# A change to a kernel

A Trainium2 kernel in Tile. Each change is traced through the code before it is run; then its result is given, and at the end why.

## The inputs

From the reference program:

~~~python
D_MODEL = 1024
BATCH = 1
SEQ = 1024
DEPTH = 2
HEAD_DIM = 64
D_MIX = D_MODEL
HA = (D_MIX // 2) // (2 * HEAD_DIM)
HB = (D_MIX // 4) // HEAD_DIM
HC = (D_MIX // 4) // HEAD_DIM
WA = HA * 2 * HEAD_DIM
WB = HB * HEAD_DIM
WC = HC * HEAD_DIM
ROT_DIM = HEAD_DIM // 4
ROPE_THETA = 500000.0
Q_BLOCK = 128
LN_EPS = 1e-5
SUBLN_EPS = 1e-5
DEEPNORM_ALPHA = (2 * DEPTH) ** 0.25
DEEPNORM_BETA = (8 * DEPTH) ** -0.25
SPLIT_SIZES = (WA, WA, WA, WA, WB, WB, WB, HB, WB, WC, WC, WC, WC)
VALUE_SEGMENTS = (2, 6, 11)
D_IN = sum(SPLIT_SIZES)
SPLIT_POINTS = tuple(int(v) for v in np.cumsum(SPLIT_SIZES)[:-1])
kernel_name = 'hybrid_diff_fox_stickbreak_heads'
_drawn_inputs = setup_inputs
def setup_inputs(seed: int = 0) -> dict:
    key = jax.random.key(seed)
    ks = jax.random.split(key, 13)
    x = jax.random.normal(ks[0], (BATCH, SEQ, D_MODEL), jnp.float32)
    ln_in_g = 1.0 + 0.02 * jax.random.normal(ks[1], (D_MODEL,), jnp.float32)
    ln_in_b = 0.02 * jax.random.normal(ks[2], (D_MODEL,), jnp.float32)
    col_scale = jnp.concatenate([
        jnp.full((n,), DEEPNORM_BETA if i in VALUE_SEGMENTS else 1.0, jnp.float32)
        for i, n in enumerate(SPLIT_SIZES)])
    w_in = (jax.random.normal(ks[3], (DEPTH, D_MODEL, D_IN), jnp.float32)
            * (D_MODEL ** -0.5) * col_scale)
    b_forget = 1.0 + 0.1 * jax.random.normal(ks[4], (DEPTH, HB), jnp.float32)
    lambda_q1 = 0.1 * jax.random.normal(ks[5], (DEPTH, HEAD_DIM), jnp.float32)
    lambda_k1 = 0.1 * jax.random.normal(ks[6], (DEPTH, HEAD_DIM), jnp.float32)
    lambda_q2 = 0.1 * jax.random.normal(ks[7], (DEPTH, HEAD_DIM), jnp.float32)
    lambda_k2 = 0.1 * jax.random.normal(ks[8], (DEPTH, HEAD_DIM), jnp.float32)
    subln_g = 1.0 + 0.02 * jax.random.normal(ks[9], (DEPTH, 2 * HEAD_DIM), jnp.float32)
    w_out = (jax.random.normal(ks[10], (DEPTH, D_MIX, D_MODEL), jnp.float32)
             * (D_MIX ** -0.5) * DEEPNORM_BETA)
    ln_g = 1.0 + 0.02 * jax.random.normal(ks[11], (DEPTH, D_MODEL), jnp.float32)
    ln_b = 0.02 * jax.random.normal(ks[12], (DEPTH, D_MODEL), jnp.float32)
    return {'x': x, 'ln_in_g': ln_in_g, 'ln_in_b': ln_in_b, 'w_in': w_in,
            'b_forget': b_forget, 'lambda_q1': lambda_q1, 'lambda_k1': lambda_k1,
            'lambda_q2': lambda_q2, 'lambda_k2': lambda_k2, 'subln_g': subln_g,
            'w_out': w_out, 'ln_g': ln_g, 'ln_b': ln_b}
def setup_inputs(seed=0):
    import zlib
    import numpy as np
    out = dict(_drawn_inputs(seed))
    spreads = {}
    factors = {'b_forget': 64.0,
     'lambda_q1': 5.308,
     'lambda_q2': 3.882,
     'lambda_k2': 5.603,
     'subln_g': 8.0}
    for name, (base, spread) in spreads.items():
        noise = np.random.default_rng([zlib.crc32(name.encode()), seed]).standard_normal(out[name].shape)
        drawn = base * np.exp(spread * noise) if base else spread * noise
        out[name] = __import__('jax').numpy.asarray(drawn.astype(out[name].dtype))
    for name, factor in factors.items():
        out[name] = (out[name] * factor).astype(out[name].dtype)
    return out
~~~

## The kernel

This version passes the check below.

~~~python
import math
from contextlib import ExitStack
import concourse.bass as bass
import concourse.tile as tile
from concourse import mybir
from concourse._compat import with_exitstack
F32 = mybir.dt.float32
F32R = mybir.dt.float32r
AF = mybir.ActivationFunctionType
ALU = mybir.AluOpType
PSUM = bass.MemoryType.PSUM
DRAM = bass.MemoryType.DRAM
P = 128
D = 1024
S = 1024
NB = S // P
NK = D // P
DEPTH = 2
HALF = 512
EPS = 1e-5
ALPHA = (2 * DEPTH) ** 0.25
QSCALE = 0.125
AQ, AK, AV, AG = 0, 512, 1024, 1536
BQ, BK, BV, BF, BG = 2048, 2304, 2560, 2816, 2820
CQ, CK, CV, CG = 3076, 3332, 3588, 3844
def f32(ap):
    return ap.bitcast(F32)
def row_pieces(n):
    cut = {640: 384, 768: 384, 896: 512, 1024: 512}.get(n, n)
    return [(0, cut)] + ([(cut, n)] if cut < n else [])
@with_exitstack
def tile_trunk(ctx, tc, x, ln_in_g, ln_in_b, w_in, b_forget, lambda_q1, lambda_k1, lambda_q2,
               lambda_k2, subln_g, w_out, ln_g, ln_b, c_ident, c_mask, c_tri, c_rope, out):
    nc = tc.nc
    const = ctx.enter_context(tc.tile_pool(name="const", bufs=1))
    sb = ctx.enter_context(tc.tile_pool(name="sb", bufs=1))
    tiny = ctx.enter_context(tc.tile_pool(name="tiny", bufs=3))
    ps = ctx.enter_context(tc.tile_pool(name="ps", bufs=1, space=PSUM))
    dr = ctx.enter_context(tc.tile_pool(name="dr", bufs=1, space=DRAM))
    bufs = {"hT": 4, "K": 4, "Q1": 8, "Q2": 4, "e": 4, "wT": 2, "v": 2, "praw": 2, "y": 2, "gate": 1,
            "ou": 2, "wraw": 3, "whi": 5, "wlo": 5, "xy": 1, "yp": 1, "cs": 1}
    pbufs = {"acc": 2, "S": 4, "T": 2}
    def big(tag, name, shape=(P, S), dt=F32):
        return sb.tile(list(shape), dt, tag=tag, name=name, bufs=bufs[tag])
    def bank(tag, name, shape=(P, HALF)):
        return ps.tile(list(shape), F32, tag=tag, name=name, bufs=pbufs[tag])
    ident = const.tile([P, P], F32, name="ident")
    mask = const.tile([P, D + P], F32, name="mask")
    mhalf = const.tile([P, 4], F32, name="mhalf")
    h_dram = [dr.tile([S, D], F32, name=f"h_dram{l}") for l in range(DEPTH)]
    y_dram = [dr.tile([D, S], F32, name=f"y_dram{l}") for l in range(DEPTH)]
    c_dram = [dr.tile([NB * 4, P], F32, name=f"c_dram{l}") for l in range(DEPTH)]
    def load_gb(g_row, b_row, key):
        gt, bt = big("praw", f"lng_{key}"), big("praw", f"lnb_{key}")
        nc.sync.dma_start(gt, g_row.partition_broadcast(P))
        nc.sync.dma_start(bt, b_row.partition_broadcast(P))
        return gt, bt
    def norm_block(r, gt, bt, key, on_act=False):
        mv = tiny.tile([P, 2], F32, tag="mv", name=f"mv_{key}")
        if on_act:
            junk = big("Q1", f"junk_{key}", (P, HALF))
            sm = tiny.tile([P, 4], F32, tag="sm", name=f"sm_{key}")
            for a in range(2):
                nc.scalar.activation(junk, r[:, a * HALF:(a + 1) * HALF], AF.Copy, accum_out=sm[:, a:a + 1])
            nc.vector.tensor_scalar(mv[:, 0:1], sm[:, 0:1], sm[:, 1:2], 1.0 / D, ALU.add, ALU.mult)
            nc.vector.tensor_scalar(mv[:, 1:2], mv[:, 0:1], -1.0, None, ALU.mult)
            for a in range(2):
                nc.scalar.activation(junk, r[:, a * HALF:(a + 1) * HALF], AF.Square, bias=mv[:, 1:2],
                                     accum_out=sm[:, 2 + a:3 + a])
            nc.vector.tensor_tensor(mv[:, 1:2], sm[:, 2:3], sm[:, 3:4], ALU.add)
            nc.vector.tensor_scalar(mv[:, 1:2], mv[:, 1:2], 1.0 / D, None, ALU.mult)
        else:
            st = tiny.tile([P, 2, 6], F32, tag="st", name=f"st_{key}")
            for a in range(2):
                nc.vector.bn_stats(st[:, a, :], r[:, a * HALF:(a + 1) * HALF])
            nc.vector.bn_aggr(mv, st)
        rs = tiny.tile([P, 1], F32, tag="rs", name=f"rs_{key}")
        nc.gpsimd.tensor_scalar(rs, mv[:, 1:2], EPS, None, ALU.add)
        nc.gpsimd.tensor_tensor(rs, rs, mhalf[:, 0:1], ALU.pow)
        nc.vector.scalar_tensor_tensor(r, r, mv[:, 0:1], gt, ALU.subtract, ALU.mult)
        nc.vector.scalar_tensor_tensor(r, r, rs, bt, ALU.mult, ALU.add)
        return r
    def new_ht(key):
        return [[big("hT", f"hT_{key}_{a}_{b}", (P, NK, HALF), F32R) for b in range(2)] for a in range(2)]
    def spread(h, blk, hts, key):
        half, c = divmod(blk, 4)
        hi, lo = hts[half]
        cols = slice(c * P, (c + 1) * P)
        for n in range(2):
            t = bank("T", f"ht_ps_{key}_{n}")
            for k in range(4):
                m = (4 * n + k) * P
                nc.tensor.transpose(out=t[:, k * P:(k + 1) * P], in_=h[:, m:m + P], identity=ident)
            t3 = t.rearrange("p (k s) -> p k s", k=4)
            hs = hi[:, 4 * n:4 * n + 4, cols]
            nc.scalar.copy(hs, t3)
            nc.vector.tensor_tensor(lo[:, 4 * n:4 * n + 4, cols], t3, f32(hs), ALU.subtract)
    def split_w(raw, shape, key, lo_engine=None):
        hi, lo = big("whi", f"whi_{key}", shape, F32R), big("wlo", f"wlo_{key}", shape, F32R)
        nc.scalar.copy(hi, raw)
        (lo_engine or nc.gpsimd).tensor_tensor(lo, raw, f32(hi), ALU.subtract)
        return hi, lo
    def load_w(layer, col, n, key, lo_engine=None):
        kn = 4 if n == P else 2
        res = []
        for k in range(0, NK, kn):
            raw = big("wraw", f"wr_{key}_{k}", (P, kn, n))
            src = w_in[layer, k * P:(k + kn) * P, col:col + n].rearrange("(k p) c -> p k c", p=P)
            nc.sync.dma_start(raw, src)
            hi, lo = split_w(raw, (P, kn, n), f"{key}_{k}", lo_engine)
            res += [(hi[:, j, :], lo[:, j, :]) for j in range(kn)]
        return res
    def proj_cols(hts, w, evac, key):
        for half in range(2):
            hhi, hlo = hts[half]
            acc = bank("acc", f"acc_{key}_{half}")
            for k in range(NK):
                whi, wlo = w[k]
                nc.tensor.matmul(acc, lhsT=whi, rhs=hhi[:, k, :], start=k == 0, stop=False)
                nc.tensor.matmul(acc, lhsT=whi, rhs=hlo[:, k, :], start=False, stop=False)
                nc.tensor.matmul(acc, lhsT=wlo, rhs=hhi[:, k, :], start=False, stop=k == NK - 1)
            evac(half, acc)
    def proj_rows(hts, ws, n, evac, key):
        for blk in range(NB):
            hhi, hlo = hts[blk // 4]
            c = slice((blk % 4) * P, (blk % 4 + 1) * P)
            acc = bank("acc", f"acr_{key}_{blk}")
            for k in range(NK):
                whi, wlo = ws[k]
                nc.tensor.matmul(acc[:, :n], lhsT=hhi[:, k, c], rhs=whi, start=k == 0, stop=False)
                nc.tensor.matmul(acc[:, :n], lhsT=hhi[:, k, c], rhs=wlo, start=False, stop=False)
                nc.tensor.matmul(acc[:, :n], lhsT=hlo[:, k, c], rhs=whi, start=False, stop=k == NK - 1)
            evac(blk, acc)
    def split_rows(src, dst, cols, scale):
        for s in range(2):
            a, b = slice(64 * s, 64 * s + 64), slice(64 - 64 * s, 128 - 64 * s)
            hi = dst[s][a, cols]
            nc.scalar.activation(hi, src[a], AF.Copy, scale=scale)
            if scale == 1.0:
                nc.vector.tensor_tensor(dst[s][b, cols], src[a], f32(hi), ALU.subtract)
            else:
                nc.vector.scalar_tensor_tensor(dst[s][b, cols], src[a], scale, f32(hi), ALU.mult, ALU.subtract)
    def swapped(q1, key):
        res = [[None, None], [None, None]]
        for half in range(2):
            for s in range(2):
                q2 = big("Q2", f"Q2_{key}_{s}_{half}", (P, HALF), F32R)
                nc.sync.dma_start(f32(q2)[0:64], f32(q1[s][half])[64:128])
                nc.sync.dma_start(f32(q2)[64:128], f32(q1[s][half])[0:64])
                res[s][half] = q2
        return res
    def proj_gate(layer, hts, col, y, key):
        w = load_w(layer, col, P, f"g{key}")
        def evac(half, acc):
            cs = slice(half * HALF, (half + 1) * HALF)
            g = big("gate", f"gate_{key}_{half}", (P, HALF))
            nc.scalar.activation(g, acc, AF.Silu)
            nc.vector.tensor_tensor(y[:, cs], y[:, cs], g, ALU.mult)
        proj_cols(hts, w, evac, f"g{key}")
    def proj_v(layer, hts, col, n, key, fx=None, ws=None):
        v = big("v", f"v_{key}", (P, NB, 256))
        ws = ws or load_w(layer, col, n, f"v{key}")
        def evac(blk, acc):
            nc.vector.tensor_copy(v[:, blk, :], acc[:, :256])
            if fx is not None:
                x_t, bias = fx
                nc.vector.tensor_tensor(x_t[:, blk * 4:blk * 4 + 4], acc[:, 256:260], bias, ALU.add)
        proj_rows(hts, ws, n, evac, f"v{key}")
        return v
    def proj_heads(layer, hts, col, is_q, key, rope=None):
        scale = QSCALE if is_q else 1.0
        res = [[None, None], [None, None]] if is_q else [None, None]
        raw = big("praw", f"praw_{key}") if rope is not None else None
        def dest(half):
            if is_q:
                for s in range(2):
                    res[s][half] = big("Q1", f"Q1_{key}_{s}_{half}", (P, HALF), F32R)
                return [res[s][half] for s in range(2)], slice(0, HALF)
            if half == 0:
                for s in range(2):
                    res[s] = big("K", f"K_{key}_{s}", (P, S), F32R)
            return res, slice(half * HALF, (half + 1) * HALF)
        def evac(half, acc):
            if rope is None:
                d, cs = dest(half)
                split_rows(acc, d, cs, scale)
                return
            hs = slice(half * HALF, (half + 1) * HALF)
            nc.scalar.activation(raw[:, hs], acc, AF.Copy, scale=scale)
            xy, yp = big("xy", f"xy_{key}_{half}", (64, HALF)), big("yp", f"yp_{key}_{half}", (32, HALF))
            for s in range(2):
                r0 = 64 * s
                nc.sync.dma_start(xy[16 * s:16 * s + 16], raw[r0:r0 + 16, hs])
                nc.sync.dma_start(xy[32 + 16 * s:32 + 16 * s + 8], raw[r0 + 8:r0 + 16, hs])
                nc.sync.dma_start(xy[32 + 16 * s + 8:32 + 16 * s + 16], raw[r0:r0 + 8, hs])
            nc.gpsimd.tensor_tensor(xy, xy, rope[:, hs], ALU.mult)
            nc.sync.dma_start(yp, xy[32:64])
            nc.gpsimd.tensor_tensor(xy[0:32], xy[0:32], yp, ALU.add)
            for s in range(2):
                nc.sync.dma_start(raw[64 * s:64 * s + 16, hs], xy[16 * s:16 * s + 16])
            d, cs = dest(half)
            split_rows(raw[:, hs], d, cs, 1.0)
        proj_cols(hts, load_w(layer, col, P, key), evac, key)
        return res
    def scores(i, kst, q1, q2, key):
        half, rows = i // 4, slice((i % 4) * P, (i % 4 + 1) * P)
        res = []
        for a, b in row_pieces((i + 1) * P):
            sc = bank("S", f"S_{key}_{a}")
            nc.tensor.matmul(sc[:, :b - a], lhsT=q1[half][:, rows], rhs=kst[:, a:b], start=True, stop=False)
            nc.tensor.matmul(sc[:, :b - a], lhsT=q2[half][:, rows], rhs=kst[:, a:b], start=False, stop=True)
            res.append((a, b, sc[:, :b - a]))
        return res
    def neg_max(pieces, other, e, key):
        lowest = 3.0e38
        for a, b, sc in pieces:
            nm = tiny.tile([P, 1], F32, tag="nm", name=f"nm_{key}_{a}", bufs=6)
            nc.vector.tensor_tensor_reduce(e[:, a:b], sc, other[:, a:b], -1.0, lowest, ALU.add, ALU.min, nm)
            lowest = nm
        return lowest
    def transposed(w, i, key):
        n = (i + 1) * P
        wt = big("wT", f"wT_{key}")
        for a in range(0, n, HALF):
            m = min(HALF, n - a)
            t = bank("T", f"T_{key}_{a}")
            for c in range(0, m, P):
                nc.tensor.transpose(out=t[:, c:c + P], in_=w[:, a + c:a + c + P], identity=ident)
            if a == 0:
                nc.scalar.copy(wt[:, a:a + m], t[:, :m])
            else:
                nc.vector.tensor_copy(wt[:, a:a + m], t[:, :m])
        return wt
    def attn_a(layer, head, kst, q1, q2, v, vcol, y, nlam, sg):
        key = f"A{layer}{head}"
        z1 = tiny.tile([P, NB], F32, tag="z1", name=f"z1_{key}", bufs=2)
        ss = tiny.tile([P, NB], F32, tag="ss", name=f"ss_{key}", bufs=2)
        ou, tails = None, []
        def tail(i, ou):
            cs = slice(i - 3, i + 1)
            rs = tiny.tile([P, 4], F32, tag="rsa", name=f"rsa_{key}_{i}", bufs=2)
            nc.vector.scalar_tensor_tensor(rs, z1[:, cs], EPS, z1[:, cs], ALU.mult, ALU.mult)
            nc.vector.tensor_tensor(rs, rs, ss[:, cs], ALU.add)
            nc.gpsimd.tensor_tensor(rs, rs, mhalf, ALU.pow)
            t = bank("T", f"To_{key}_{i}")
            for b in range(4):
                nc.vector.tensor_scalar(ou[:, b, :], ou[:, b, :], rs[:, b:b + 1], None, ALU.mult)
                nc.tensor.transpose(out=t[:, b * P:(b + 1) * P], in_=ou[:, b, :], identity=ident)
            nc.vector.tensor_scalar(y[:, (i - 3) * P:(i + 1) * P], t, sg, None, ALU.mult)
        for i in range(NB):
            n = (i + 1) * P
            es = []
            for s in range(2):
                k2 = f"{key}_{i}_{s}"
                sc = scores(i, kst[s], q1[s], q2[s], k2)
                e = big("e", f"e_{k2}")
                nm = neg_max(sc, mask[:, D + P - n:], e, k2)
                if s == 0:
                    z = z1[:, i:i + 1]
                else:
                    z = tiny.tile([P, 1], F32, tag="z2", name=f"z2_{k2}")
                nc.scalar.activation(e[:, :n], e[:, :n], AF.Exp, bias=nm, scale=-1.0, accum_out=z)
                es.append(e)
            c = tiny.tile([P, 1], F32, tag="c", name=f"c_{key}_{i}")
            nc.vector.reciprocal(c, z)
            nc.vector.scalar_tensor_tensor(c, c, nlam, z1[:, i:i + 1], ALU.mult, ALU.mult)
            w = es[0]
            nc.vector.scalar_tensor_tensor(w[:, :n], es[1][:, :n], c, w[:, :n], ALU.mult, ALU.add)
            wt = transposed(w, i, f"{key}_{i}")
            o = bank("T", f"O_{key}_{i}")
            for j in range(i + 1):
                nc.tensor.matmul(o[:, :P], lhsT=wt[:, j * P:(j + 1) * P], rhs=v[:, j, vcol:vcol + P],
                                 start=j == 0, stop=j == i)
            if i % 4 == 0:
                ou = big("ou", f"ou_{key}_{i}", (P, 4, P))
            nc.vector.tensor_copy(ou[:, i % 4, :], o[:, :P])
            nc.scalar.activation(es[1][:, :P], ou[:, i % 4, :], AF.Square, scale=P ** -0.5, accum_out=ss[:, i:i + 1])
            if i % 4 == 3:
                tails.append((i, ou))
            if i == 5:
                tail(*tails.pop())
        return lambda: tail(*tails.pop())
    def attn_pair(layer, kind, pair, kst, q1, q2, v, y, negc=None):
        key = f"{kind}{layer}{pair}"
        for i in (range(NB) if kind == "C" else range(NB - 1, -1, -1)):
            n = (i + 1) * P
            wts = []
            for s in range(2):
                k2 = f"{key}_{i}_{s}"
                sc = scores(i, kst[s], q1[s], q2[s], k2)
                if kind == "B":
                    diag = negc[s][:, n - P:n]
                    nc.gpsimd.tensor_tensor(diag, diag, mask[:, D:], ALU.add)
                    w = big("e", f"e_{k2}")
                    nm = neg_max(sc, negc[s], w, k2)
                    z = tiny.tile([P, 1], F32, tag="z2", name=f"z2_{k2}")
                    nc.scalar.activation(w[:, :n], w[:, :n], AF.Exp, bias=nm, scale=-1.0, accum_out=z)
                    nc.vector.reciprocal(z, z)
                    nc.vector.tensor_scalar(w[:, :n], w[:, :n], z, None, ALU.mult)
                else:
                    f, w = big("e", f"f_{k2}"), big("e", f"s_{k2}")
                    for a, b, p in sc:
                        nc.scalar.activation(f[:, a:b], p, AF.Sigmoid, scale=-1.0)
                        nc.scalar.activation(w[:, a:b], p, AF.Sigmoid)
                    fr = f[:, :n][:, ::-1]
                    nc.vector.tensor_tensor_scan(fr, fr, mask[:, :n], 0.0, ALU.mult, ALU.max)
                    nc.gpsimd.memset(w[:, n - 1:n], 0.0)
                    nc.vector.tensor_tensor(w[:, :n - 1], w[:, :n - 1], f[:, 1:n], ALU.mult)
                wts.append(transposed(w, i, k2))
            o = bank("T", f"O_{key}_{i}")
            for j in range(i + 1):
                for s in range(2):
                    vc = (2 * pair + s) * 64
                    nc.tensor.matmul(o[64 * s:64 * s + 64, :P], lhsT=v[:, j, vc:vc + 64],
                                     rhs=wts[s][:, j * P:(j + 1) * P], start=j == 0, stop=j == i)
            nc.vector.tensor_copy(y[:, i * P:(i + 1) * P], o[:, :P])
    def layer_scalars(layer):
        lam_init = 0.8 - 0.6 * math.exp(-0.3 * layer)
        ex = []
        for n, (a, b) in enumerate(((lambda_q1, lambda_k1), (lambda_q2, lambda_k2))):
            lt = big("ou", f"lt_{layer}{n}", (P, 2, 64))
            nc.sync.dma_start(lt[:, 0, :], a[layer].partition_broadcast(P))
            nc.sync.dma_start(lt[:, 1, :], b[layer].partition_broadcast(P))
            d = tiny.tile([P, 1], F32, tag="ld", name=f"ld_{layer}{n}", bufs=2)
            nc.vector.tensor_tensor_reduce(lt[:, 0, :], lt[:, 0, :], lt[:, 1, :], 1.0, 0.0, ALU.mult, ALU.add, d)
            nc.scalar.activation(d, d, AF.Exp)
            ex.append(d)
        nlam = tiny.tile([P, 1], F32, tag="nlam", name=f"nlam_{layer}", bufs=2)
        nc.vector.scalar_tensor_tensor(nlam, ex[1], -lam_init, ex[0], ALU.add, ALU.subtract)
        sg = tiny.tile([P, 1], F32, tag="sg", name=f"sg_{layer}", bufs=2)
        nc.sync.dma_start(sg, subln_g[layer].unsqueeze(1))
        nc.vector.tensor_scalar(sg, sg, 1.0 - lam_init, None, ALU.mult)
        bias = tiny.tile([P, 4], F32, tag="bf", name=f"bf_{layer}", bufs=2)
        nc.sync.dma_start(bias, b_forget[layer].partition_broadcast(P))
        return nlam, sg, bias
    def forget(layer, xt):
        n = NB * 4
        def t(nm):
            return tiny.tile([P, n], F32, tag=f"fg{nm}", name=f"fg{nm}_{layer}", bufs=1)
        a, u, w, d = t("a"), t("u"), t("w"), t("d")
        tri = big("ou", f"tri_{layer}", (P, 2, P))
        nc.sync.dma_start(tri, c_tri)
        nc.vector.scalar_tensor_tensor(a, xt, -1.0, xt, ALU.mult, ALU.max)
        nc.scalar.activation(u, a, AF.Exp, scale=-1.0)
        nc.vector.tensor_scalar(w, u, 1.0, None, ALU.add)
        nc.vector.scalar_tensor_tensor(d, w, -1.0, u, ALU.add, ALU.subtract)
        nc.vector.reciprocal(a, w)
        nc.vector.tensor_tensor(d, d, a, ALU.mult)
        nc.scalar.activation(w, w, AF.Ln)
        nc.vector.tensor_tensor(w, w, d, ALU.subtract)
        nc.vector.scalar_tensor_tensor(xt, xt, 0.0, w, ALU.min, ALU.subtract)
        c = bank("T", f"cps_{layer}")
        nc.tensor.matmul(c[:, :n], lhsT=tri[:, 0, :], rhs=xt, start=True, stop=False)
        for b in range(1, NB):
            nc.tensor.matmul(c[:, 4 * b:n], lhsT=tri[:, 1, :], rhs=xt[:, :n - 4 * b], start=False, stop=b == NB - 1)
        nc.vector.tensor_scalar(u, c[:, :n], -1.0, None, ALU.mult)
        ct = bank("T", f"ctp_{layer}")
        nc.tensor.transpose(out=ct[:n, :P], in_=u, identity=ident)
        cs = big("ou", f"cs_{layer}", (n, P))
        nc.vector.tensor_copy(cs, ct[:n, :P])
        nc.sync.dma_start(c_dram[layer], cs)
        negc = []
        cv = c_dram[layer].rearrange("(b h) s -> h b s", h=4)
        pair = big("v", f"negc_{layer}", (P, 2, NB, P))
        for hh, m in enumerate((big("cs", f"negc_{layer}0", (P, NB, P)), big("praw", f"negc_{layer}1", (P, NB, P)),
                                pair[:, 0], pair[:, 1])):
            nc.sync.dma_start(m, cv[hh].partition_broadcast(P))
            negc.append(m.rearrange("p b s -> p (b s)"))
        return negc
    OUT_ORDER = (6, 7, 0, 1, 2, 3, 4, 5)
    def load_wout(layer):
        halves = []
        def take(tag):
            name = f"wo_{layer}_{len(halves)}"
            size = {"K": 2, "v": 4, "cs": 2}.get(tag, 1)
            t = big(tag, name, (P, size, HALF), F32R)
            halves.extend(t[:, m, :] for m in range(size))
        for tag, count in (("K", 2), ("Q1", 4), ("xy", 1), ("yp", 1), ("cs", 1), ("Q1", 4), ("Q2", 4), ("K", 2), ("v", 2)):
            for _ in range(count):
                take(tag)
        res = {}
        for n, e in enumerate(OUT_ORDER):
            his, los = halves[4 * n:4 * n + 2], halves[4 * n + 2:4 * n + 4]
            for a in range(2):
                raw = big("wraw", f"wor_{layer}_{e}_{a}", (P, HALF))
                nc.sync.dma_start(raw, w_out[layer, e * P:(e + 1) * P, a * HALF:(a + 1) * HALF])
                nc.scalar.copy(his[a], raw)
                nc.vector.tensor_tensor(los[a], raw, f32(his[a]), ALU.subtract)
            res[e] = list(zip(his, los))
        return res
    def out_block(layer, blk, wo, ylast, key):
        rows = slice(blk * P, (blk + 1) * P)
        yhi, ylo = big("e", f"yhi_{key}", (P, NK, P), F32R), big("e", f"ylo_{key}", (P, NK, P), F32R)
        for e0, en in ((0, 4), (4, 1), (6, 2)):
            raw = big("wraw", f"yr_{key}_{e0}", (P, en, P))
            nc.sync.dma_start(raw, y_dram[layer][e0 * P:(e0 + en) * P, rows].rearrange("(k p) s -> p k s", p=P))
            nc.scalar.copy(yhi[:, e0:e0 + en, :], raw)
            nc.gpsimd.tensor_tensor(ylo[:, e0:e0 + en, :], raw, f32(yhi[:, e0:e0 + en, :]), ALU.subtract)
        r = big("y", f"r_{key}")
        nc.sync.dma_start(r, h_dram[layer][rows, :])
        accs = [bank("S", f"aco_{key}_{a}") for a in range(2)]
        for a in range(2):
            cs = slice(a * HALF, (a + 1) * HALF)
            for n, e in enumerate(OUT_ORDER):
                whi, wlo = wo[e][a]
                if e == 5:
                    yh, yl = ylast[0][:, rows], ylast[1][:, rows]
                else:
                    yh, yl = yhi[:, e, :], ylo[:, e, :]
                nc.tensor.matmul(accs[a], lhsT=yh, rhs=whi, start=n == 0, stop=False)
                nc.tensor.matmul(accs[a], lhsT=yh, rhs=wlo, start=False, stop=False)
                nc.tensor.matmul(accs[a], lhsT=yl, rhs=whi, start=False, stop=n == NK - 1)
            nc.vector.scalar_tensor_tensor(r[:, cs], r[:, cs], ALPHA, accs[a], ALU.mult, ALU.add)
        return r
    nc.vector.memset(mhalf, -0.5)
    gt = bt = wv0 = None
    hts = new_ht("0")
    for blk in range(NB):
        r = big("e" if blk < 4 else "K", f"x_{blk}")
        nc.sync.dma_start(r, x[0, blk * P:(blk + 1) * P, :])
        if blk == 0:
            gt, bt = load_gb(ln_in_g, ln_in_b, "in")
            nc.sync.dma_start(ident, c_ident)
            wv0 = load_w(0, CV, 256, "vC00", nc.vector)
        norm_block(r, gt, bt, f"in{blk}", blk % 2 == 1)
        spread(r, blk, hts, f"in{blk}")
        nc.sync.dma_start(h_dram[0][blk * P:(blk + 1) * P, :], r)
    nc.sync.dma_start(mask, c_mask)
    COLS = {"q": {"C": CQ, "A": AQ, "B": BQ}, "k": {"C": CK, "A": AK, "B": BK}, "g": {"C": CG, "A": AG, "B": BG}}
    EBASE = {"A": 0, "B": 4, "C": 6}
    START = ("vC0", "qC0", "kC0")
    FOLLOW = {"C0": ("qC1", "kC1", "qA0"), "C1": ("kA0", "vA0", "gC0", "qA1"), "A0": ("kA1", "gC1", "vA2", "qA2"),
              "A1": ("kA2", "gA0", "qA3"), "A2": ("kA3", "gA1", "vB0"), "A3": ("qB0", "kB0", "gA2"),
              "B0": ("qB1", "kB1", "gA3"), "B1": ("gB0", "gB1")}
    for layer in range(DEPTH):
        got, vs, ys, extra = {}, {}, {}, {}
        def project(step):
            op, kind, n = step[0], step[1], int(step[2])
            u = step[1:]
            key = f"{op}{kind}{layer}{n}"
            if op in "qk":
                got[step] = proj_heads(layer, hts, COLS[op][kind] + P * n, op == "q", key,
                                       extra["rope"] if kind == "A" else None)
            elif op == "v":
                col, width = {"C": (CV, 256), "A": (AV + P * n, 256), "B": (BV, 260)}[kind]
                fx = None
                if kind == "B":
                    xt = tiny.tile([P, NB * 4], F32, tag="fx", name=f"fx_{layer}", bufs=1)
                    fx = (xt, extra["bias"])
                vs[u] = vs[f"{kind}{n + 1}"] = proj_v(layer, hts, col, width, key, fx, wv0 if layer == 0 and kind == "C" else None)
                if kind == "B":
                    extra["negc"] = forget(layer, xt)
            else:
                y = ys.pop(u)
                proj_gate(layer, hts, COLS["g"][kind] + P * n, y, key)
                if u != "B1":
                    e = EBASE[kind] + n
                    nc.sync.dma_start(y_dram[layer][e * P:(e + 1) * P, :], y)
                    return
                extra["ylast"] = yl = (big("wT", f"ylhi_{layer}", (P, S), F32R), big("wT", f"yllo_{layer}", (P, S), F32R))
                for a in range(2):
                    cs = slice(a * HALF, (a + 1) * HALF)
                    nc.scalar.copy(yl[0][:, cs], y[:, cs])
                    nc.vector.tensor_tensor(yl[1][:, cs], y[:, cs], f32(yl[0][:, cs]), ALU.subtract)
        for step in START:
            project(step)
        extra["rope"] = big("cs", f"rope_{layer}", (64, S))
        nc.sync.dma_start(extra["rope"], c_rope)
        nlam, sg, extra["bias"] = layer_scalars(layer)
        for u, steps in FOLLOW.items():
            kind, m = u[0], int(u[1])
            key = f"{kind}{layer}{m}"
            q1, kst = got.pop("q" + u), got.pop("k" + u)
            q2 = swapped(q1, key)
            y = ys[u] = big("y", f"y_{key}")
            if kind == "A":
                rest = attn_a(layer, m, kst, q1, q2, vs[u], (m % 2) * P, y, nlam, sg)
            else:
                attn_pair(layer, kind, m, kst, q1, q2, vs[u], y, extra["negc"][2 * m:2 * m + 2] if kind == "B" else None)
            for n, step in enumerate(steps):
                project(step)
                if kind == "A" and n == 0:
                    rest()
        ylast = extra["ylast"]
        gt, bt = load_gb(ln_g[layer], ln_b[layer], f"l{layer}")
        wo = load_wout(layer)
        last = layer == DEPTH - 1
        nxt = None if last else new_ht(str(layer + 1))
        for blk in range(NB):
            key = f"o{layer}{blk}"
            r = out_block(layer, blk, wo, ylast, key)
            norm_block(r, gt, bt, key)
            rows = slice(blk * P, (blk + 1) * P)
            if last:
                nc.sync.dma_start(out[0, rows, :], r)
            else:
                spread(r, blk, nxt, key)
                nc.sync.dma_start(h_dram[layer + 1][rows, :], r)
        hts = nxt
_INS = ["x", "ln_in_g", "ln_in_b", "w_in", "b_forget", "lambda_q1", "lambda_k1", "lambda_q2",
        "lambda_k2", "subln_g", "w_out", "ln_g", "ln_b"]
def _constants():
    import numpy as np
    ident = np.eye(P, dtype=np.float32)
    qi, ki = np.arange(P)[:, None], np.arange(P)[None, :]
    inv = np.float32(500000.0) ** (-np.arange(0, 16, 2, dtype=np.float32) / np.float32(16))
    ang = (np.arange(S, dtype=np.float32)[:, None] * inv[None, :].astype(np.float32)).astype(np.float32)
    cos, sin = np.cos(ang).T.astype(np.float32), np.sin(ang).T.astype(np.float32)
    return {
        "c_ident": ident,
        "c_mask": np.concatenate([ident[:, ::-1], np.zeros((P, D - P), np.float32),
                                  np.where(ki <= qi, 0.0, -1e30).astype(np.float32)], axis=1),
        "c_tri": np.stack([(qi <= ki).astype(np.float32), np.ones((P, P), np.float32)], axis=1),
        "c_rope": np.concatenate([np.tile(np.concatenate([cos, cos]), (2, 1)),
                                  np.tile(np.concatenate([-sin, sin]), (2, 1))]),
    }
def kernel(**inputs):
    import numpy as np
    import concourse.bacc as bacc
    from concourse.bass_utils import run_bass_kernel_spmd
    nc = bacc.Bacc("TRN2", target_bir_lowering=False, num_devices=1)
    arrays, args = {}, []
    for name, a in [(n, inputs[n]) for n in _INS] + list(_constants().items()):
        a = np.ascontiguousarray(a)
        arrays[f"in_{name}_dram"] = a
        args.append(nc.dram_tensor(f"in_{name}_dram", a.shape, mybir.dt.from_np(a.dtype), kind="ExternalInput").ap())
    args.append(nc.dram_tensor("out_dram", (1, S, D), F32, kind="ExternalOutput").ap())
    with tile.TileContext(nc) as tc:
        tile_trunk(tc, *args)
    r = run_bass_kernel_spmd(nc, [arrays], core_ids=[0])
    return r.results[0]["out_dram"]
~~~

## The check

Each version is built for the chip and then run in the instruction-level simulator with its race detector on. The run must end, and the outputs must be finite and agree with the reference within bounds. A version can fail by a data race, a semaphore race, a deadlock, NaN or inf, wrong values, a read of memory that it has not written, or a refusal by the build. The simulator fills memory that was never written with NaN and refuses most reads of bytes that still belong to an earlier tile. Tile gives a tile its slot at its first write; tiles of one tag take their slots in the order in which the code first writes them, while other ready work may be reordered; a deadlock over slots is found when the kernel is built. The race detector takes semaphore waits and drains, with what follows from them, as order. Queue order serves between TensorE's matmuls and transposes, except in the row-tile case below; on another engine it does not order a compute instruction's write after an earlier compute instruction's read, whatever the distance. It also counts as data races, when nothing orders them, two engines on one PSUM bank and 32-partition quadrant, reads included; two matmuls from different row tiles of one tiling mode into one bank and quadrant; and two Pool instructions in which different Q7 cores both read or both write the same 16 partitions, the cores being counted from each operand's start partition. A wait on an engine's compute instruction covers its earlier compute instructions. Most reads of SBUF or PSUM bytes last written under another tensor's name are refused, padding included.

## Change 1, to the kernel above

~~~diff
--- before.py
+++ after.py
@@ -28,6 +28,8 @@
 def row_pieces(n):
     cut = {640: 384, 768: 384, 896: 512, 1024: 512}.get(n, n)
     return [(0, cut)] + ([(cut, n)] if cut < n else [])
+SCORE_US = [2 * sum(0.0945 if b - a == P else (b - a) / 2370 for a, b in row_pieces((i + 1) * P)) for i in range(NB)]
+LAG = (0, 1, 2, 4)
 @with_exitstack
 def tile_trunk(ctx, tc, x, ln_in_g, ln_in_b, w_in, b_forget, lambda_q1, lambda_k1, lambda_q2,
                lambda_k2, subln_g, w_out, ln_g, ln_b, c_ident, c_mask, c_tri, c_rope, out):
@@ -119,6 +121,7 @@
                 nc.tensor.matmul(acc, lhsT=whi, rhs=hhi[:, k, :], start=k == 0, stop=False)
                 nc.tensor.matmul(acc, lhsT=whi, rhs=hlo[:, k, :], start=False, stop=False)
                 nc.tensor.matmul(acc, lhsT=wlo, rhs=hhi[:, k, :], start=False, stop=k == NK - 1)
+                yield 0.65
             evac(half, acc)
     def proj_rows(hts, ws, n, evac, key):
         for blk in range(NB):
@@ -130,6 +133,7 @@
                 nc.tensor.matmul(acc[:, :n], lhsT=hhi[:, k, c], rhs=whi, start=k == 0, stop=False)
                 nc.tensor.matmul(acc[:, :n], lhsT=hhi[:, k, c], rhs=wlo, start=False, stop=False)
                 nc.tensor.matmul(acc[:, :n], lhsT=hlo[:, k, c], rhs=whi, start=False, stop=k == NK - 1)
+                yield 0.33
             evac(blk, acc)
     def split_rows(src, dst, cols, scale):
         for s in range(2):
@@ -140,9 +144,9 @@
                 nc.vector.tensor_tensor(dst[s][b, cols], src[a], f32(hi), ALU.subtract)
             else:
                 nc.vector.scalar_tensor_tensor(dst[s][b, cols], src[a], scale, f32(hi), ALU.mult, ALU.subtract)
-    def swapped(q1, key):
+    def swapped(q1, key, halves):
         res = [[None, None], [None, None]]
-        for half in range(2):
+        for half in halves:
             for s in range(2):
                 q2 = big("Q2", f"Q2_{key}_{s}_{half}", (P, HALF), F32R)
                 nc.sync.dma_start(f32(q2)[0:64], f32(q1[s][half])[64:128])
@@ -156,7 +160,7 @@
             g = big("gate", f"gate_{key}_{half}", (P, HALF))
             nc.scalar.activation(g, acc, AF.Silu)
             nc.vector.tensor_tensor(y[:, cs], y[:, cs], g, ALU.mult)
-        proj_cols(hts, w, evac, f"g{key}")
+        yield from proj_cols(hts, w, evac, f"g{key}")
     def proj_v(layer, hts, col, n, key, fx=None, ws=None):
         v = big("v", f"v_{key}", (P, NB, 256))
         ws = ws or load_w(layer, col, n, f"v{key}")
@@ -165,7 +169,7 @@
             if fx is not None:
                 x_t, bias = fx
                 nc.vector.tensor_tensor(x_t[:, blk * 4:blk * 4 + 4], acc[:, 256:260], bias, ALU.add)
-        proj_rows(hts, ws, n, evac, f"v{key}")
+        yield from proj_rows(hts, ws, n, evac, f"v{key}")
         return v
     def proj_heads(layer, hts, col, is_q, key, rope=None):
         scale = QSCALE if is_q else 1.0
@@ -200,7 +204,7 @@
                 nc.sync.dma_start(raw[64 * s:64 * s + 16, hs], xy[16 * s:16 * s + 16])
             d, cs = dest(half)
             split_rows(raw[:, hs], d, cs, 1.0)
-        proj_cols(hts, load_w(layer, col, P, key), evac, key)
+        yield from proj_cols(hts, load_w(layer, col, P, key), evac, key)
         return res
     def scores(i, kst, q1, q2, key):
         half, rows = i // 4, slice((i % 4) * P, (i % 4 + 1) * P)
@@ -234,20 +238,8 @@
     def attn_a(layer, head, kst, q1, q2, v, vcol, y, nlam, sg):
         key = f"A{layer}{head}"
         z1 = tiny.tile([P, NB], F32, tag="z1", name=f"z1_{key}", bufs=2)
-        ss = tiny.tile([P, NB], F32, tag="ss", name=f"ss_{key}", bufs=2)
-        ou, tails = None, []
-        def tail(i, ou):
-            cs = slice(i - 3, i + 1)
-            rs = tiny.tile([P, 4], F32, tag="rsa", name=f"rsa_{key}_{i}", bufs=2)
-            nc.vector.scalar_tensor_tensor(rs, z1[:, cs], EPS, z1[:, cs], ALU.mult, ALU.mult)
-            nc.vector.tensor_tensor(rs, rs, ss[:, cs], ALU.add)
-            nc.gpsimd.tensor_tensor(rs, rs, mhalf, ALU.pow)
-            t = bank("T", f"To_{key}_{i}")
-            for b in range(4):
-                nc.vector.tensor_scalar(ou[:, b, :], ou[:, b, :], rs[:, b:b + 1], None, ALU.mult)
-                nc.tensor.transpose(out=t[:, b * P:(b + 1) * P], in_=ou[:, b, :], identity=ident)
-            nc.vector.tensor_scalar(y[:, (i - 3) * P:(i + 1) * P], t, sg, None, ALU.mult)
-        for i in range(NB):
+        ws, wts, ous = {}, {}, {}
+        def soft(i):
             n = (i + 1) * P
             es = []
             for s in range(2):
@@ -255,36 +247,52 @@
                 sc = scores(i, kst[s], q1[s], q2[s], k2)
                 e = big("e", f"e_{k2}")
                 nm = neg_max(sc, mask[:, D + P - n:], e, k2)
-                if s == 0:
-                    z = z1[:, i:i + 1]
-                else:
-                    z = tiny.tile([P, 1], F32, tag="z2", name=f"z2_{k2}")
+                z = z1[:, i:i + 1] if s == 0 else tiny.tile([P, 1], F32, tag="z2", name=f"z2_{k2}")
                 nc.scalar.activation(e[:, :n], e[:, :n], AF.Exp, bias=nm, scale=-1.0, accum_out=z)
                 es.append(e)
             c = tiny.tile([P, 1], F32, tag="c", name=f"c_{key}_{i}")
             nc.vector.reciprocal(c, z)
             nc.vector.scalar_tensor_tensor(c, c, nlam, z1[:, i:i + 1], ALU.mult, ALU.mult)
-            w = es[0]
-            nc.vector.scalar_tensor_tensor(w[:, :n], es[1][:, :n], c, w[:, :n], ALU.mult, ALU.add)
-            wt = transposed(w, i, f"{key}_{i}")
+            nc.vector.scalar_tensor_tensor(es[0][:, :n], es[1][:, :n], c, es[0][:, :n], ALU.mult, ALU.add)
+            ws[i] = es[0]
+            return 2 * SCORE_US[i]
+        def turn(i):
+            wts[i] = transposed(ws.pop(i), i, f"{key}_{i}")
+            return 0.11 * (i + 1)
+        def mix(i):
+            wt = wts.pop(i)
             o = bank("T", f"O_{key}_{i}")
             for j in range(i + 1):
                 nc.tensor.matmul(o[:, :P], lhsT=wt[:, j * P:(j + 1) * P], rhs=v[:, j, vcol:vcol + P],
                                  start=j == 0, stop=j == i)
             if i % 4 == 0:
-                ou = big("ou", f"ou_{key}_{i}", (P, 4, P))
-            nc.vector.tensor_copy(ou[:, i % 4, :], o[:, :P])
-            nc.scalar.activation(es[1][:, :P], ou[:, i % 4, :], AF.Square, scale=P ** -0.5, accum_out=ss[:, i:i + 1])
-            if i % 4 == 3:
-                tails.append((i, ou))
-            if i == 5:
-                tail(*tails.pop())
-        return lambda: tail(*tails.pop())
+                ous[i // 4] = big("ou", f"ou_{key}_{i}", (P, 4, P))
+            nc.vector.tensor_copy(ous[i // 4][:, i % 4, :], o[:, :P])
+            return 0.22 * (i + 1)
+        def close(i):
+            if i % 4 != 3:
+                return 0.0
+            ou, cs = ous.pop(i // 4), slice(i - 3, i + 1)
+            t = bank("T", f"To_{key}_{i}")
+            ss = tiny.tile([P, 4], F32, tag="ss", name=f"ss_{key}_{i}", bufs=2)
+            rs = tiny.tile([P, 4], F32, tag="rsa", name=f"rsa_{key}_{i}", bufs=2)
+            for b in range(4):
+                nc.scalar.activation(t[:, b * P:(b + 1) * P], ou[:, b, :], AF.Square, scale=P ** -0.5,
+                                     accum_out=ss[:, b:b + 1])
+            nc.vector.scalar_tensor_tensor(rs, z1[:, cs], EPS, z1[:, cs], ALU.mult, ALU.mult)
+            nc.vector.tensor_tensor(rs, rs, ss, ALU.add)
+            nc.gpsimd.tensor_tensor(rs, rs, mhalf, ALU.pow)
+            for b in range(4):
+                nc.vector.tensor_scalar(ou[:, b, :], ou[:, b, :], rs[:, b:b + 1], None, ALU.mult)
+                nc.tensor.transpose(out=t[:, b * P:(b + 1) * P], in_=ou[:, b, :], identity=ident)
+            nc.vector.tensor_scalar(y[:, (i - 3) * P:(i + 1) * P], t, sg, None, ALU.mult)
+            return 0.44
+        return [(i, soft, turn, mix, close) for i in range(NB)]
     def attn_pair(layer, kind, pair, kst, q1, q2, v, y, negc=None):
         key = f"{kind}{layer}{pair}"
-        for i in (range(NB) if kind == "C" else range(NB - 1, -1, -1)):
+        ws, wts = {}, {}
+        def soft(i):
             n = (i + 1) * P
-            wts = []
             for s in range(2):
                 k2 = f"{key}_{i}_{s}"
                 sc = scores(i, kst[s], q1[s], q2[s], k2)
@@ -306,14 +314,23 @@
                     nc.vector.tensor_tensor_scan(fr, fr, mask[:, :n], 0.0, ALU.mult, ALU.max)
                     nc.gpsimd.memset(w[:, n - 1:n], 0.0)
                     nc.vector.tensor_tensor(w[:, :n - 1], w[:, :n - 1], f[:, 1:n], ALU.mult)
-                wts.append(transposed(w, i, k2))
+                ws[i, s] = w
+            return 2 * SCORE_US[i]
+        def turn(i):
+            wts[i] = [transposed(ws.pop((i, s)), i, f"{key}_{i}_{s}") for s in range(2)]
+            return 0.22 * (i + 1)
+        def mix(i):
+            wt = wts.pop(i)
             o = bank("T", f"O_{key}_{i}")
             for j in range(i + 1):
                 for s in range(2):
                     vc = (2 * pair + s) * 64
                     nc.tensor.matmul(o[64 * s:64 * s + 64, :P], lhsT=v[:, j, vc:vc + 64],
-                                     rhs=wts[s][:, j * P:(j + 1) * P], start=j == 0, stop=j == i)
+                                     rhs=wt[s][:, j * P:(j + 1) * P], start=j == 0, stop=j == i)
             nc.vector.tensor_copy(y[:, i * P:(i + 1) * P], o[:, :P])
+            return 0.24 * (i + 1)
+        order = range(NB) if kind == "C" else range(NB - 1, -1, -1)
+        return [(i, soft, turn, mix, None) for i in order]
     def layer_scalars(layer):
         lam_init = 0.8 - 0.6 * math.exp(-0.3 * layer)
         ex = []
@@ -439,20 +456,23 @@
             u = step[1:]
             key = f"{op}{kind}{layer}{n}"
             if op in "qk":
-                got[step] = proj_heads(layer, hts, COLS[op][kind] + P * n, op == "q", key,
-                                       extra["rope"] if kind == "A" else None)
+                got[step] = yield from proj_heads(layer, hts, COLS[op][kind] + P * n, op == "q", key,
+                                                  extra["rope"] if kind == "A" else None)
+                if op == "q":
+                    got["2" + u] = swapped(got[step], key, (1, 0) if kind == "B" else (0, 1))
             elif op == "v":
                 col, width = {"C": (CV, 256), "A": (AV + P * n, 256), "B": (BV, 260)}[kind]
                 fx = None
                 if kind == "B":
                     xt = tiny.tile([P, NB * 4], F32, tag="fx", name=f"fx_{layer}", bufs=1)
                     fx = (xt, extra["bias"])
-                vs[u] = vs[f"{kind}{n + 1}"] = proj_v(layer, hts, col, width, key, fx, wv0 if layer == 0 and kind == "C" else None)
+                vs[u] = vs[f"{kind}{n + 1}"] = yield from proj_v(
+                    layer, hts, col, width, key, fx, wv0 if layer == 0 and kind == "C" else None)
                 if kind == "B":
                     extra["negc"] = forget(layer, xt)
             else:
                 y = ys.pop(u)
-                proj_gate(layer, hts, COLS["g"][kind] + P * n, y, key)
+                yield from proj_gate(layer, hts, COLS["g"][kind] + P * n, y, key)
                 if u != "B1":
                     e = EBASE[kind] + n
                     nc.sync.dma_start(y_dram[layer][e * P:(e + 1) * P, :], y)
@@ -463,24 +483,49 @@
                     nc.scalar.copy(yl[0][:, cs], y[:, cs])
                     nc.vector.tensor_tensor(yl[1][:, cs], y[:, cs], f32(yl[0][:, cs]), ALU.subtract)
         for step in START:
-            project(step)
+            for _ in project(step):
+                pass
         extra["rope"] = big("cs", f"rope_{layer}", (64, S))
         nc.sync.dma_start(extra["rope"], c_rope)
         nlam, sg, extra["bias"] = layer_scalars(layer)
+        pipe, cursor, finished = [], 0, {}
+        def advance():
+            nonlocal cursor
+            cost = 0.0
+            for stage, lag in reversed(list(enumerate(LAG))):
+                at = cursor - lag
+                if 0 <= at < len(pipe):
+                    u, blk = pipe[at]
+                    if blk[1 + stage] is not None:
+                        cost += blk[1 + stage](blk[0])
+                    if stage == len(LAG) - 1:
+                        finished[u] = finished.get(u, 0) + 1
+            cursor += 1
+            return cost
         for u, steps in FOLLOW.items():
             kind, m = u[0], int(u[1])
             key = f"{kind}{layer}{m}"
-            q1, kst = got.pop("q" + u), got.pop("k" + u)
-            q2 = swapped(q1, key)
+            q1, kst, q2 = got.pop("q" + u), got.pop("k" + u), got.pop("2" + u)
             y = ys[u] = big("y", f"y_{key}")
             if kind == "A":
-                rest = attn_a(layer, m, kst, q1, q2, vs[u], (m % 2) * P, y, nlam, sg)
+                blocks = attn_a(layer, m, kst, q1, q2, vs[u], (m % 2) * P, y, nlam, sg)
             else:
-                attn_pair(layer, kind, m, kst, q1, q2, vs[u], y, extra["negc"][2 * m:2 * m + 2] if kind == "B" else None)
-            for n, step in enumerate(steps):
-                project(step)
-                if kind == "A" and n == 0:
-                    rest()
+                blocks = attn_pair(layer, kind, m, kst, q1, q2, vs[u], y,
+                                   extra["negc"][2 * m:2 * m + 2] if kind == "B" else None)
+            pipe += [(u, blk) for blk in blocks]
+            fill_all = sum({"v": 21.0}.get(st[0], 10.4) for st in steps)
+            attn_all = 2 * sum(SCORE_US) + (0.33 if kind == "A" else 0.46) * 36
+            filled = attended = 0.0
+            for step in steps:
+                if step[0] == "g":
+                    while finished.get(step[1:], 0) < NB:
+                        attended += advance()
+                for cost in project(step):
+                    filled += cost
+                    while cursor < len(pipe) and attended / attn_all < filled / fill_all:
+                        attended += advance()
+            while cursor < len(pipe):
+                advance()
         ylast = extra["ylast"]
         gt, bt = load_gb(ln_g[layer], ln_b[layer], f"l{layer}")
         wo = load_wout(layer)
~~~

### Trace

1. The hunks in order.
- New constants `SCORE_US` and `LAG`, host numbers only.
- `proj_cols` and `proj_rows` yield after each k; tag `acc`.
- `swapped` takes `halves`; tags `Q1`, `Q2`.
- `proj_gate`, `proj_v`, `proj_heads` become generators.
- `attn_a` becomes `soft`, `turn`, `mix`, `close`; tags `e`, `S`, `T`, `wT`, `ou`, `z1`, and `ss`, now [P,4]. The Square output moves from `es[1]` to PSUM `t`.
- `attn_pair` is split likewise, without `close`.
- `project` is a generator and calls `swapped` early, storing `got["2" + u]`.
- The driver has `pipe`, `cursor`, `finished`, `advance`.

2. Are all generators driven? START uses `for _ in project(step)`; FOLLOW uses `for cost in project(step)`; inner calls use `yield from`. `got["2C0"]` comes from START's qC0, and each later unit's q step stands in an earlier FOLLOW entry (qC1 and qA0 in C0, qB1 in B0). `nonlocal cursor` finds a local of `tile_trunk`, and `pipe +=` extends the same list. The Python holds.

3. Does every stage run? At cursor c the order is close(c-4), mix(c-2), turn(c-1), soft(c). A unit starting at base b ends with cursor b+8; its close(7) runs at b+11, inside the next unit. For B1, `while finished.get(step[1:], 0) < NB` keeps advancing past `len(pipe)` until at = last block, so all mixes precede gB1. gC0 in C1 forces cursor through b+3. No gate reads an unfinished y.

4. Slots of `e` (4). Kind C: soft(i) writes f0, w0, f1, w1, all four. w0 and w1 live until turn(i), traced at the next advance before soft(i+1). Kind A uses two. `wT` (2): mix(i-1) is traced before turn(i), and turn takes at most two. No cycle.

5. Slots of `Q2` (4), now written a unit or two early. In C0, qC1's swap wants slots that C0's `scores` still read. Do those scores depend on the waiting DMAs? They need qC0, kC0, the C0 swap, `S` and `e`, all traced or unrelated. qA0's swap waits for C1's soft, whose K and Q2 come earlier. qA1's swap (last in C1) waits for A0's soft, needing kA0, traced first. The same chain holds to qB1. B blocks run 7 down to 0 and `(1, 0)` writes half 1 first; `res[s][half]` is indexed by half, so the values stay in place. It closes.

6. `Q1` (8) and `K` (4). qC1 takes the free four; qA0 takes C0's as soft(0..3) and soft(4..7) finish. kA0 takes C0's K after all C0 softs are traced; kA1 takes C1's. Each k step from kA0 on writes over a unit whose softs ended at `while cursor < len(pipe)`. No wait points back.

7. `v` (2): vA2 replaces vC0, read by C1's mixes that lag into A0. gC1 precedes vA2 and forces them. vB0 replaces vA0; gA1 precedes it. `negc` pair replaces vA2 and waits for A3's mix(7), in B0's first advances; B0 uses only the `cs` and `praw` parts, so A3's tail and B0 need nothing from the pair. B1 reads it later. `cs` holds the rope until kA3, which is before vB0.

8. `y` (2): y_A0 is first written at A0's close(3), after gC0. y_B0 is first written at B0's b+2, while y_A3 lives; y_A2 was released by gA2 in A3. y_B1 needs y_A3's release, from gA3 in B0. Closed.

9. `ou` (2) with `T` order is the dangerous one. ou0 lives from mix(0) at b+2 to close(3) at b+7; ou1 from mix(4) at b+6 to close(7) at b+11. Both slots are held between b+6 and b+7, and between b+2 and b+3 with the previous unit's ou1. `forget` writes `tri` in `ou`, then bank `c` in `T` whose matmul reads `tri`. If both slots were held there, `tri` would wait for a close whose `To` bank comes after `c` in tag T: a cycle. Where does `forget` fall?

10. `forget` runs after vB0's last yield in A2. Costs: kA3 16 × 0.65 = 10.4, gA1 10.4, vB0 64 × 0.33 = 21.12, so filled 41.92 against fill_all 10.4+10.4+21.0 = 41.8, ratio 1.003. The eight advances of A2 cost attn_all + 0.88. The last one, b+7, costs about 1.73 (soft 7) + 0.77 (turn 6) + 1.32 (mix 5) + 0.44 (close 3) = 4.26, so before it attended is about attn_all - 3.4, below the ratio. Hence b+7 runs before `forget`. close(3) has been traced; only ou1 is held. `tri` takes ou0's slot, `c` follows, and `cs` takes tri's slot after the matmuls. A3's mix(0) at b+10 waits only for `cs`, whose DMA is independent. The suspicion closes on the loop condition `attended / attn_all < filled / fill_all`.

11. `layer_scalars` uses `ou` before the pipe holds anything. `z1` (2): unit u ends at b+11, u+2 starts at b+16. `ss` and `rsa` are made in the same `close`. Fine.

12. New Square: ScalarE writes `t[:, b*P:(b+1)*P]`, fp32 PSUM, 128 columns in one bank. The Trainium skill's PSUM page permits 4-byte ScalarE writes. TensorE transposes then write the same bank; two engines there at once would collide. Each transpose reads `ou` after the `tensor_scalar` by `rs`, which follows `ss` from all four Squares, so all Squares precede the transposes. The same page says ScalarE writes leave the written bits alone; the transposes replace the data, as before. `ss` column b is the mean square of the unscaled `ou[:, b, :]`, read before the scaling; values are unchanged.

13. Accumulation groups now interleave: an `acc` group stays open while `S`, `T` matmuls with start=True run. Banks are 2+4+2 = 8, one per tile, so clearing one bank's bits leaves the others. In `mix` of `attn_pair` the two s groups write partitions 0–63 and 64–127, disjoint quadrants.

14. B's mask: `diag` of block i is changed in soft(i), and later blocks read only `negc[s]` up to smaller n. The pipe keeps 7..0, so it is added once and never reread. SBUF does not grow through `ss` (two slots of 8 columns to 4).

15. Weighing: no certain fault stands. The riskiest new accesses are `tri` in `ou` during A2, closed by the advance at b+7 preceding `forget`, and the Squares into `t`, closed by the chain through `rs`. Some risk remains of a slot cycle in the longer overlap. The forecast is a pass.

Verdict before the run: it passes the check (chance of passing: 80 in 100).

### Result

The version passed the check.

## Why change 1 passed

A near version deadlocked:

~~~text
DeadlockException: Deadlock detected!
Tile O_C00_0_842 (needed by I-843, InstMatmult from kernel.py::328) is waiting for a slot of tag 'T' of pool 'ps' (bufs=2); all of that tag's slots are held by T_C00_1_0_0_833, T_C00_1_1_0_838.
Tile wT_C00_1_0_832 (needed by I-836, InstTensorCopy from kernel.py::234) is waiting for a slot of tag 'wT' of pool 'sb' (bufs=2); all of that tag's slots are held by wT_C00_0_0_798, wT_C00_0_1_802.
Tile s_C00_3_1_866 (needed by I-868, InstActivation from kernel.py::312) is waiting for a slot of tag 'e' of pool 'sb' (bufs=4); all of that tag's slots are held by f_C00_3_1_865, s_C00_2_0_816, s_C00_2_1_826, s_C00_3_0_856.
[cut]
~~~

From that version to this one:

~~~diff
--- before.py
+++ after.py
@@ -493,5 +493,5 @@
             nonlocal cursor
             cost = 0.0
-            for stage, lag in enumerate(LAG):
+            for stage, lag in reversed(list(enumerate(LAG))):
                 at = cursor - lag
                 if 0 <= at < len(pipe):
~~~

The place that could break is `turn(i)`. For kind C it fills both `wT` slots, while `mix(i-1)` still reads the pair made one advance earlier. `reversed(list(enumerate(LAG)))` makes each advance trace `close(c-4)`, `mix(c-2)`, `turn(c-1)`, `soft(c)`. The `O` bank and the last reads of the old `wT` pair thus come before the new `T` banks and `wT` tiles.

The near version used `enumerate(LAG)`, so at cursor 2 it traced `turn(1)` before `mix(0)`. Its message shows the cycle:
- `T_C00_1_0_0_833` and `T_C00_1_1_0_838` hold both `T` slots until they are copied out;
- the copy into `wT_C00_1_0_832` waits for `wT_C00_0_0_798` and `wT_C00_0_1_802`;
- only `mix(0)` frees those, and its `O_C00_0_842` waits for a `T` slot.

The `e` line has the same reversed order: `soft(3)` asks for slots while `s_C00_2_0_816` and `s_C00_2_1_826` wait for `turn(2)`, traced later and behind the blocked banks.

The deciding rule is stated with the check: tiles of one tag are first written in code order. The slot counts (`wT` 2, `T` 2, `e` 4) come from the code. The build found the near version's deadlock, so no program reached a chip.

The trace in hindsight. The forecast was right. Step 4 decided it: "mix(i-1) is traced before turn(i), and turn takes at most two", together with turn before the next soft. That is exactly the order the near version lost. Recounted: 16 × 0.65 = 10.4, 64 × 0.33 = 21.12, sum 41.92 against 41.8, and a last advance of 1.73 + 0.77 + 1.32 + 0.44 = 4.26. The pass settles step 9's doubt about `tri` in `ou` and step 15's doubt about slot cycles in the longer overlap, for the build. No step rested on left-out lines.

To carry over. When a loop is turned into a software pipeline over shared tags, write out one advance in trace order and check that each stage that frees slots comes before the stage that refills them, as with `mix(i-1)` before `turn(i)` on `wT` and `T`.
